# A change to a kernel

A Trainium2 kernel in raw Bass. Each change is traced through the code before it is run; then its result is given, and at the end why.

## The inputs

From the reference program:

~~~python
D_MODEL = 1024
BATCH = 1
SEQ = 256
DEPTH = 2
HEAD_DIM = 64
MIX_WIDTH = D_MODEL
A_HEADS = 4
DIFF_QK_DIM = HEAD_DIM // 2
DIFF_V_DIM = HEAD_DIM
B_HEADS = 6
C_HEADS = 6
DILATED_PATTERNS = ((128, 1), (512, 4), (2048, 16))
Q_BLOCK = 128
ROPE_THETA = 10000.0
D_FF = 2816
CONV_WIDTH = 3
NORM_EPS = 1e-6
SUBLN_EPS = 1e-5
FORGET_BIAS_INIT = 4.0
A_Q = A_HEADS * 2 * DIFF_QK_DIM
A_K = A_HEADS * 2 * DIFF_QK_DIM
A_V = A_HEADS * DIFF_V_DIM
B_W = B_HEADS * HEAD_DIM
C_W = C_HEADS * HEAD_DIM
IN_COLS = A_Q + A_K + A_V + 3 * B_W + 3 * C_W + C_HEADS
GRID_W = 64
EPS = 1e-6
NA_HEADS = 6
NA_WIN_H = 8
NA_WIN_W = 16
A_WIDTH = NA_HEADS * HEAD_DIM
MLA_HEADS = 6
MLA_Q_RANK = 256
MLA_KV_RANK = 128
MLA_NOPE = 64
MLA_ROPE = 32
MLA_QK = MLA_NOPE + MLA_ROPE
MLA_V = 64
B_WIDTH = MLA_HEADS * MLA_V
CONV_GROUPS = 4
CONV_CH = CONV_GROUPS * HEAD_DIM
CONV_W = 3
C_WIDTH = CONV_CH
D_MIX = A_WIDTH + B_WIDTH + C_WIDTH
IN_COLS_2 = sum(IN_SIZES)
N_EXPERTS = 16
EXPERT_FF = 1024
def setup_inputs(seed=0):
    out = dict(first_inputs(seed))
    for name, value in second_inputs(seed + 1).items():
        if name != "x":
            out[name + "_2"] = value
    return out
def setup_inputs(seed=0):
    import zlib
    import numpy as np
    out = dict(_drawn_inputs(seed))
    spreads = {}
    factors = {'g_attn': 3.952,
     'diff_lambda': 3.565,
     'subln_g': 5.825,
     'g_mlp': 3.276,
     'conv_b': 4.23,
     'q_norm_a_2': 3.117,
     'k_norm_a_2': 3.32,
     'cq_norm_2': 3.652,
     'q_norm_b_2': 3.806,
     'k_norm_b_2': 3.653,
     'b_router_2': 8.0}
    for name, (base, spread) in spreads.items():
        noise = np.random.default_rng([zlib.crc32(name.encode()), seed]).standard_normal(out[name].shape)
        drawn = base * np.exp(spread * noise) if base else spread * noise
        out[name] = jnp.asarray(drawn.astype(out[name].dtype))
    for name, factor in factors.items():
        out[name] = (out[name] * factor).astype(out[name].dtype)
    return out
~~~

## The kernel

This version passes the check below. Parts that the changes do not touch are left out, as marked.

~~~python
import math
from contextlib import ExitStack
import numpy as np
import concourse.bass as bass
from concourse import mybir
T, D, DEPTH = 256, 1024, 2
NK = D // 128
FF = 2816
NF = FF // 128
SLOT = 2064
RING_A = 6
NW = 5
# ... lines 13 to 17 left out
V_AT = {"A": 0, "B": 256, "C": 640}
VECS = [(0, v) for v in range(2, 6)] + [(1, v) for v in range(6)]
VEC_AT = {
    ("attention", 0): [((5, 6, 7, 8), (0, 2)), ((9, 10, 11, 12), (0, 3)), ((13, 15, 17, 18), (0, 4))],
    ("unit", 0): [((4, 5, 6, 7), (0, 5)), ((8, 9, 11, 12), (1, 0)), ((14, 16, 17, 18), (1, 1))],
# ... lines 23 to 28 stand in the diff
RING_B = 5
# ... lines 30 to 36 stand in the diff
        self.sem = lane.sem
class Sent:
    def __init__(self, sem, value):
        self.sem, self.value = sem, value
class Lane:
    def __init__(self, sem):
        self.sem, self.todo = sem, []
    def put(self, make, *after):
        tok = Token(self)
        self.todo.append((make, tuple(flat(after)), tok))
        return tok
    def dma(self, out, in_, sent, *after):
        self.todo.append((lambda e: e.dma_start(out, in_).then_inc(sent.sem, 16), after, None))
        return sent
    def emit(self, eng):
        seen = {}
        for make, after, tok in self.todo:
            for t in flat(after):
                if seen.get(id(t.sem), 0) < t.value:
# ... lines 56 to 70 left out
        for _, after, _ in lane.todo:
# ... lines 72 to 83 left out
        self.ap, self.free, self.taken, self.left = ap, [], False, 0
    def leave(self, *toks):
        Place.turns += 1
        self.free, self.taken, self.left = list(toks), False, Place.turns
# ... lines 88 to 90 left out
    def next(self):
        place = self.places[self.n % len(self.places)]
        assert not place.taken
        place.taken = True
        self.n += 1
        return place
class Pick(Turn):
    def next(self):
        place = min((p for p in self.places if not p.taken), key=lambda p: p.left)
        place.taken = True
        return place
# ... lines 102 to 107 left out
    def __init__(self, ap, sem, before=(), openings=None):
        self.ap, self.sem, self.count, self.before, self.openings = ap, sem, 0, before, openings
        self.at = -1.0
def build(nc, io, n1=DEPTH, n2=DEPTH):
# ... lines 112 to 114 left out
    with ctx:
        def sem(name):
            return ctx.enter_context(nc.semaphore(name))
        def keep(name, shape, dt=F32):
            return ctx.enter_context(nc.sbuf_tensor(name, shape, dt))
        pe, act, dve, pool, sp = lanes = [Lane(sem(f"s_{n}")) for n in ("pe", "act", "dve", "pool", "sp")]
        bank = [Place(ctx.enter_context(nc.psum_tensor(f"bank{i}", [128, 512], F32))[:, :]) for i in range(8)]
        psum = Pick(bank)
        X = keep("X", [128, NK, T])
# ... lines 124 to 128 left out
        both = keep("both", [128, 256])
        ident, ones = both[:, 0:128], both[:, 128:256]
# ... lines 131 to 144 left out
        got_both = act.dma(both[:, :], io["both"], Sent(s_both, 16))
# ... lines 146 to 152 left out
        steps, hooks = [], {}
        def misc(fn):
# ... lines 155 to 160 stand in the diff
            src = load.slot[:, off:off + n]
            hi, lo = place.ap[0][:, 0:n], place.ap[1][:, 0:n]
            a = act.put(lambda e: e.copy(hi, src), load.sent, place.free)
            b = dve.put(lambda e: e.tensor_tensor(lo, src, hi.bitcast(F32), ALU.subtract), a, load.sent)
            load.done.append(b)
            return [a, b]
        def run_steps(slots, wp, aside, split_before=()):
# ... lines 168 to 172 left out
            for i, load in enumerate(stream):
# ... lines 174 to 181 left out
                load.slot, load.sent = s.ap, Sent(s.sem, s.count)
# ... lines 183 to 222 left out
        def mm(out, lhsT, rhs, start, stop, *after, group=False):
            return pe.put(lambda e: e.matmul(out, lhsT, rhs, start=start, stop=stop, skip_group_check=group), *after)
        def squares(chunks, toks, turn=None):
            out = []
            for c, t in zip(chunks, toks):
                s = (turn or sq_turn).next()
                out.append((s, act.put(lambda e, c=c, s=s: e.activation(s.ap, c, AF.Square), t, s.free)))
            return out
        def rms(chunks, toks, b, ones_ap, width, e_col, sq=None):
            n = len(chunks)
            for k in range(n):
                s, q = sq[k] if sq else squares(chunks[k:k + 1], toks[k:k + 1])[0]
                m = mm(b.ap[:, 0:T], ones_ap, s.ap, k == 0, k == n - 1, q, got_both, b.free if k == 0 else None)
                s.leave(m)
            r = rs_turn.next()
            l = act.put(lambda e: e.activation(r.ap, b.ap[:, 0:T], AF.Ln, bias=eps[:, e_col:e_col + 1],
                                               scale=1.0 / width), m, r.free, set_eps)
            b.leave(l)
            return r, act.put(lambda e: e.activation(r.ap, r.ap, AF.Exp, scale=-0.5), l)
# ... lines 242 to 314 left out
        one = ExitStack()
        def tmp(name, shape, dt=F32):
            return one.enter_context(nc.sbuf_tensor(name, shape, dt))
        cst = tmp("cst", [128, C_END])
        V = tmp("V", [128, 2, 1024])
# ... lines 320 to 348 left out
        two = ExitStack()
        def tmp2(name, shape, dt=F32):
            return two.enter_context(nc.sbuf_tensor(name, shape, dt))
        shared = ExitStack()
        with shared:
            def tmp3(name, shape, dt=F32):
                return shared.enter_context(nc.sbuf_tensor(name, shape, dt))
            WH2 = tmp3("WH2", [128, 3, 1024], F32R)
            WL2 = tmp3("WL2", [128, 3, 1024], F32R)
# ... lines 358 to 365 stand in the diff
            CH = tmp3("CH", [128, 3, T], F32R)
            CL = tmp3("CL", [128, 3, T], F32R)
            Vm = tmp3("Vm", [128, 2, 384])
            tls = tmp3("tls", [128, 3, 512])
            rs2 = tmp3("rs2", [128, 2, 512])
# ... lines 371 to 391 left out
        cs2 = tmp2("cs2", [128, K_END])
        sm2 = tmp2("sm2", [128, DEPTH, Z_END])
        oraw = tmp2("oraw", [128, NK, T])
# ... lines 395 to 445 left out
        def spread():
# ... lines 447 to 459 left out
        def modulation(layer, v):
            sums = []
            def step(i):
                def part(got):
# ... lines 464 to 472 left out
                    if i == 3:
                        o, a = modc[:, layer, 8 * v:8 * v + 8], small[:, layer, S_BMOD + 8 * v:S_BMOD + 8 * v + 8]
                        mod_tok[layer][v] = dve.put(lambda e: e.tensor_tensor(o, o, a, ALU.add), sums, got_small)
                        if v in (1, 4):
                            gain = S_GATT if v == 1 else S_GMLP
                            a_tok[layer][v // 3] = dve.put(lambda e: e.scalar_tensor_tensor(
                                acol[:, layer, v // 3, :], o, 1.0, small[:, layer, gain:gain + 8], ALU.add, ALU.mult),
# ... lines 480 to 486 stand in the diff
        def lambdas(layer):
# ... lines 488 to 500 left out
        lam_tok = []
# ... lines 502 to 536 left out
        def layer_one(layer):
# ... lines 538 to 551 left out
            if layer == 0:
# ... lines 553 to 560 left out
                def start_0():
# ... lines 562 to 566 left out
                    sq = squares([X[:, k, :] for k in range(2)], x_tok)
                    for k in range(2, NK):
                        s1, q1 = squares([X[:, k, :]], [x_tok[k]])[0]
# ... lines 570 to 584 left out
                for k in range(NK):
                    def part(w, wt, k=k):
                        product_v(k, 0, w[0], wt[0])
                        if k + 1 < NK:
                            columns_0(k + 1)
                        return [product_v(k, 1, w[0], wt[0])]
# ... lines 591 to 594 left out
            else:
                extra = vectors("attention", 1)
# ... lines 597 to 599 left out
                for k in range(NK):
                    def part(w, wt, k=k):
                        product_v(k, 0, w[0], wt[0])
                        return [product_v(k, 1, w[0], wt[0])]
# ... lines 604 to 610 stand in the diff
                for c in range(2):
                    for n in range(3):
                        b, e = bank[2 + 3 * c + n], min(344 * n + 344, 1024)
                        o, i = V[:, c, 344 * n:e], b.ap[:, 0:e - 344 * n]
                        t = act.put(lambda e, o=o, i=i: e.copy(o, i), st["v", c, n], v_free)
# ... lines 616 to 622 left out
            def log_sigmoid():
# ... lines 624 to 627 left out
                tl = act.put(lambda e: e.activation(lg, ex, AF.Ln, bias=1.0), te)
# ... lines 629 to 633 left out
            def forget():
# ... lines 635 to 639 left out
                out = [act.put(lambda e: e.copy(RF[32:38, :], b.ap[32:38, 0:256]), m, z_RF, LF_free)]
                for h in range(6):
                    out.append(act.put(lambda e, h=h: e.activation(LF[0:6, h, :], b.ap[0:6, 0:256], AF.Copy,
# ... lines 643 to 653 stand in the diff
                q = {}
                def half(j):
# ... lines 656 to 670 left out
                def evac():
# ... lines 672 to 676 left out
                def rope():
                    raw, t1 = q["raw"], t1_turn.next()
# ... lines 679 to 681 left out
                    def two(ap):
                        return ap.rearrange("p (a t) -> p a t", a=2)
                    cos = cst[:, co:co + 256].unsqueeze(1).to_broadcast([128, 2, 256])
                    sin = cst[:, si:si + 256].unsqueeze(1).to_broadcast([128, 2, 256])
# ... lines 686 to 693 left out
                def scores(u):
# ... lines 695 to 713 left out
                def probs(h):
                    p_, w_, x = q["soft", h]
                    q["p", h] = p_, weigh(p_, w_, x)
                    w_.leave(*q["p", h][1])
                def second(h):
                    _, w0, x0 = q["soft", 2 * h]
                    p1, w1, x1 = q["soft", 2 * h + 1]
                    g = weigh(p1, w1, x1, lam[:, layer, 4:5], lam_tok[layer])
                    w1.leave(*g)
                    rec, den = w0.ap[:, 2, :], w0.ap[:, 1, :]
                    q["w", h] = g, dve.put(lambda e: e.reciprocal(rec, den), x0)
                def differ(h):
                    p0, w0, _ = q["soft", 2 * h]
                    p1 = q["soft", 2 * h + 1][0]
                    g, r = q["w", h]
                    out = []
                    for c, (at, n) in enumerate(((0, 128), (128, 256))):
                        out.append(dve.put(lambda e, c=c, at=at, n=n: e.scalar_tensor_tensor(
                            p0.ap[:, at:at + n], p0.ap[:, at:at + n], w0.ap[:, 2, c:c + 1], p1.ap[:, at:at + n],
                            ALU.mult, ALU.add), r, g[c]))
                    p1.leave(out[1])
                    w0.leave(out[1])
                    q["p", h] = p0, out
                def turn(h):
                    pl, pt_tok = q["p", h]
                    b, o = psum.next(), pt_turn.next()
                    for n, (src, dst) in enumerate(((0, 0), (128, 128), (256, 256))):
                        m = pe.put(lambda e, src=src, dst=dst: e.transpose(b.ap[:, dst:dst + 128],
                                                                           pl.ap[:, src:src + 128], ident),
                                   pt_tok, got_cst, b.free)
                    pl.leave(m)
                    t = act.put(lambda e: e.copy(o.ap, b.ap[:, 0:384]), m, o.free)
                    b.leave(t)
                    q["pt", h] = o, t
                def pv(h):
# ... lines 749 to 760 left out
                def square():
                    s = q["s"] = sq_turn.next()
                    q["sq"] = act.put(lambda e: e.activation(s.ap, q["ob"].ap[:, 0:T], AF.Square), q["o", 0], q["o", 1], s.free)
                def heads():
                    done = [q["o", 0], q["o", 1]]
                    o_b = q["ob"]
                    raw = o_b.ap[:, 0:T]
# ... lines 768 to 785 left out
                    if kind == "A":
                        f.leave(hi, lo)
                    else:
# ... lines 789 to 819 stand in the diff
            def residual(gate, key, accs):
                def fn(dc):
# ... lines 822 to 847 left out
            def project(k):
                def fn(w, wt):
                    if k == 0:
                        acc.extend(psum.next() for _ in range(4))
# ... lines 852 to 854 left out
                return [(oload[k // 2], 1024 * (k % 2), 1024)], fn
# ... lines 856 to 868 stand in the diff
            misc(norm2)
# ... lines 870 to 967 left out
            for j in range(2, NF):
                up_half(j, 0)
                up_half(j, 1)
# ... lines 971 to 977 stand in the diff
                    direct(v_halves[0][i][0], split_v(i))
            down_last()
            misc(give)
        for layer in range(n1):
            layer_one(layer)
        first_in, x_mm, x_end = {}, [], []
# ... lines 984 to 1007 left out
        ring_b = ring_a + [Slot(ringB[:, i, :], sem(f"s_rb{i}"), x_end) for i in range(RING_B)]
        guests = [[Slot(ap, sem(f"s_g{n}{i}"), (), []) for i, ap in enumerate(aps)] for n, aps in enumerate((
# ... lines 1010 to 1012 left out
        guest_end = []
        s_k2, s_z2 = sem("s_k2"), sem("s_z2")
        got_cs2, got_sm2 = Sent(s_k2, 16), Sent(s_z2, 16)
        tl_turn = Turn([Place(tls[:, i, :]) for i in range(3)])
        rs2_turn = Turn([Place(rs2[:, i, :]) for i in range(2)])
        rt_turn = Turn([Place(rt2[:, :])])
# ... lines 1019 to 1022 left out
        sqk_p = Place(sqk)
        xs_turn = Turn([Place(XS)])
        bm_free, vn_free, vm_free, kr_free, c_free, oraw_free = [], [], [], [], [], [[] for _ in range(NK)]
# ... lines 1026 to 1028 left out
        def halves(ap):
            return ap.rearrange("p (a t) -> p a t", a=2)
        def layer_two(layer):
            zm = sm2[:, layer, :]
            st = {}
            nb, ob = bank[2], bank[7]
            ab = Pick([bank[i] for i in (0, 1, 3, 4, 5, 6)])
# ... lines 1036 to 1040 left out
            def table(*got):
                out = []
                for i, (slot, sent) in enumerate(got):
                    src = slot[:, 0:1152].rearrange("p (r k) -> p r k", r=36)
                    nm = cs2[:, K_NM + 32 * i:K_NM + 32 * i + 32].unsqueeze(1).to_broadcast([128, 36, 32])
                    out.append(pool.put(lambda e, src=src, nm=nm, i=i: e.tensor_tensor(
                        BM[:, :, 32 * i:32 * i + 32], src, nm, ALU.add), sent, got_cs2, bm_free))
                st["bm"] = out
# ... lines 1049 to 1055 stand in the diff
                bm_free[:] = bm_free + guest_end
            misc(again)
            direct(bt, table)
# ... lines 1059 to 1065 left out
            for i in range(NK // 2):
                def part(w, wt, i=i):
                    for k in (2 * i, 2 * i + 1):
                        at = 416 * (k % 2)
                        for c in range(2):
                            b = bank[4 + c]
                            for n, (hs, a) in enumerate(((GH, 0), (GH, 1), (GL, 0))):
                                m = mm(b.ap[:, 0:416], hs[:, k, 128 * c:128 * c + 128], w[0][a][:, at:at + 416],
                                       k == 0 and n == 0, k == NK - 1 and n == 2, wt, h_tok[k], b.free if k == 0 else None)
                            st["v", c] = m
                    return [m]
                dense([v_halves[layer][i]], part)
            def values():
                out = []
                for c in range(2):
# ... lines 1081 to 1115 stand in the diff
                def fn(w, wt):
                    at = b_at(j)
                    for k in range(NK):
                        for n, (a, h) in enumerate(((0, GH), (0, GL), (1, GH))):
# ... lines 1120 to 1126 left out
            def two_chunks(load, keys):
                where = {}
                def b_at(j):
                    if j == 0:
                        where["b"] = ab.next()
                    return where["b"], 256 * j
# ... lines 1133 to 1142 stand in the diff
                def square():
                    b, m = st[keys[0]][0], st[keys[-1]][2]
                    s = w["s"] = tl_turn.next()
                    w["q"] = act.put(lambda e: e.activation(s.ap[:, 0:256 * n], b.ap[:, 0:256 * n], AF.Square), m, s.free)
                def scale():
# ... lines 1148 to 1154 left out
                    last, parts = [], []
# ... lines 1156 to 1203 left out
            def turn(q, h):
                p, g = q["p", h]
                b, o = ab.next(), ptb_turn.next()
                for c in range(2):
                    for kc in range(2):
                        m = pe.put(lambda e, c=c, kc=kc: e.transpose(
                            b.ap[:, 256 * kc + 128 * c:256 * kc + 128 * c + 128],
                            p.ap[:, 256 * c + 128 * kc:256 * c + 128 * kc + 128], ident), g[c], b.free)
                p.leave(m)
                t = act.put(lambda e: e.copy(o.ap, b.ap), m, o.free)
                b.leave(t)
                q["pt", h] = o, t
            def pv(q, h, Vt, v_tok, at, freed):
                o, t = q["pt", h]
                for kc in range(2):
                    m = mm(ob.ap[64 * h:64 * h + 64, 0:T], Vt[:, kc, at:at + 64], o.ap[:, 256 * kc:256 * kc + 256],
                           kc == 0, kc == 1, t, v_tok, ob.free)
                o.leave(m)
                q["o", h] = m
                if freed is not None:
                    freed[:] = [m]
            def keep_heads(q, c):
                t = dve.put(lambda e: e.tensor_copy(oraw[:, c, :], ob.ap[:, 0:T]), q["o", 0], q["o", 1], oraw_free[c])
                ob.leave(t)
                st["o", c] = t
            def near(i, at):
                q = {}
                def square():
                    b, _, m = st["ka", i]
                    tl = q["qk"] = tl_turn.next()
                    q["s"] = act.put(lambda e: e.activation(tl.ap, b.ap, AF.Square), m, tl.free)
                def norms():
                    b, _, m = st["ka", i]
                    tl, r, s = q["qk"], rs2_turn.next(), q["s"]
# ... lines 1238 to 1249 left out
                def scores(h):
                    b, tl = ab.next(), q["qk"]
                    r = slice(64 * h, 64 * h + 64)
                    for c in range(2):
                        m = mm(b.ap[:, 256 * c:256 * c + 256], tl.ap[r, 128 * c:128 * c + 128], tl.ap[r, 256:512], c == 0,
                               True, q["tok"], b.free, group=True)
# ... lines 1256 to 1268 stand in the diff
                    w, wt = w[0], wt[0]
                    bq, bk, bv = ab.next(), ab.next(), ab.next()
                    for h in range(2):
                        for k in range(2):
                            for n, (a, c) in enumerate(((0, CH), (0, CL), (1, CH))):
# ... lines 1274 to 1291 left out
                def squares2():
                    tl = q["q"] = tl_turn.next()
                    bq, bk = q["bq"], q["bk"]
                    q["s"] = act.put(lambda e: e.activation(tl.ap, bq.ap, AF.Square), q["m"], tl.free)
                    q["sk"] = act.put(lambda e: e.activation(sqk[0:64, :], bk.ap[0:64, :], AF.Square), q["m"], sqk_p.free,
                                      st["z"])
# ... lines 1298 to 1304 stand in the diff
                    l, x = put_rsqrt(r.ap, nb.ap, 96, [m, r.free], 0, eps[:, 3:4])
                    nb.leave(l)
                    t = dve.put(lambda e: e.scalar_tensor_tensor(tl.ap, b.ap, zm[:, Z_QB:Z_QB + 1], r.ap, ALU.mult, ALU.mult),
                                x, m, got_sm2)
                    r.leave(t)
                    b.leave(t)
                    q["qt"] = t
                def keys():
                    b, kb, m = q["bk"], q["kb"], q["mk"]
                    tl, r = tl_turn.next(), rs2_turn.next()
                    l, x = put_rsqrt(r.ap, kb.ap, 96, [m, r.free])
# ... lines 1316 to 1322 stand in the diff
                        kr_free[:] = [u]
                    r.leave(t, u)
                    b.leave(t)
# ... lines 1326 to 1338 stand in the diff
                def scores(h):
                    b, tq, tk = ab.next(), q["q"], q["k"]
                    for c in range(2):
                        m = mm(b.ap[:, 256 * c:256 * c + 256], tq.ap[0:96, 256 * h + 128 * c:256 * h + 128 * c + 128],
                               tk.ap[0:96, 256 * h:256 * h + 256], c == 0, True, q["qt"], q["kt"], b.free, group=True)
                    if h == 1:
                        tq.leave(m)
# ... lines 1346 to 1359 stand in the diff
                    b2, at2, m2 = st["cc", i]
                    hc, u = hc_turn.next(), t_turn.next()
                    x = act.put(lambda e: e.copy(hc.ap, b.ap[:, at:at + 256]), m2, hc.free,
# ... lines 1363 to 1385 left out
                return fn
# ... lines 1387 to 1396 stand in the diff
                        g = dve.put(lambda e, f=f, c=c: e.scalar_tensor_tensor(
                            f.ap, oraw[:, c, :], zm[:, Z_ON + c:Z_ON + c + 1], r.ap, ALU.mult, ALU.mult), t, f.free, got_sm2)
                        hi = act.put(lambda e, f=f, c=c: e.copy(hi_of[:, c, :], f.ap), g,
# ... lines 1400 to 1481 left out
            for at, n, args in ((1, 2, (0, 2, 256, Z_CQ)), (2, 1, (2, 1, 128, Z_CKV))):
                first, second = low(*args)
# ... lines 1484 to 1505 left out
            for at, args in ((n + 3, ([0, 1, 2], 384, CH, CL)), (n + 5, ([3, 4, 5], 384, GH, GL)),
                             (n + 6, ([6, 7], 256, GH, GL))):
                first, second = section(*args)
# ... lines 1509 to 1513 left out
            def opening(g, load):
                over = []
                for s in guests[g]:
                    s.openings.append((load, over))
                def fn():
                    over.extend(lane.todo[-1][2] for lane in (pe, act, dve, pool))
                return fn
# ... lines 1521 to 1530 stand in the diff
                t = dve.put(lambda e: e.tensor_copy(lgs, lb.ap[:, 0:T]), m, st["gw"])
# ... lines 1532 to 1540 left out
                def part(i):
                    return rtr[:, i, :].rearrange("p (c e) -> p c e", c=2)
                lg, af, ex, se, pos, key = (part(i) for i in range(6))
# ... lines 1544 to 1570 left out
                t0 = dve.put(lambda e: e.tensor_copy(a0, b.ap[0:16, 0:T]), m, r_free)
# ... lines 1572 to 1652 left out
                    def part(*got, k=k):
                        xs, xt = st["xs", g]
                        for n in range(4):
                            b = bank[n]
                            for e, (slot, sent) in enumerate(got):
                                m = mm(b.ap[32 * e:32 * e + 32, :], xs.ap[:, k, 32 * e:32 * e + 32],
                                       slot[:, 512 * n:512 * n + 512], k == 0, k == NK - 1, sent, xt[k // 4],
                                       b.free if k == 0 else None)
                        q["gu"] = m
                        if k == NK - 1:
                            xs.leave(m)
                        return m
# ... lines 1665 to 1697 left out
                    def part(*got):
                        for i, (f, n) in enumerate(cuts):
                            b = bank[4 + n]
                            for e, (slot, sent) in enumerate(got):
                                m = mm(b.ap[32 * e:32 * e + 32, :], HT[:, f, 32 * e:32 * e + 32],
                                       slot[:, 512 * i:512 * i + 512], f == 0, f == NK - 1, sent, q["ht"],
                                       b.free if f == 0 else None)
                            q["dn", n] = m
                        return m
# ... lines 1707 to 1764 left out
        for layer in range(n2):
            layer_two(layer)
        run_steps(ring_b + [s for g in guests for s in g], wp2, {RING_A: [(cs2[:, :], io["cs2"], got_cs2, x_end), (sm2[:, :, :], io["small2"], got_sm2, x_end)]},
                  v_split)
# ... lines 1769 to 1786 left out
def constants():
# ... lines 1788 to 1794 left out
    mult = ((d >= 0) & (d <= 128)) * 1.0 + ((d >= 0) & (d % 4 == 0)) + ((d >= 0) & (d % 16 == 0))
    mult = np.where(mult > 0, 8.0 * np.log(np.maximum(mult, 1.0)), BIG)
    c[:, C_MULT:C_MULT + 128], c[:, C_MULT + 128:C_MULT + 384] = mult[0:128, 0:128], mult[128:256]
    for dim, at_r, at_c, at_s in ((32, C_RA, C_CA, C_SA), (64, C_RB, C_CB, C_SB)):
        half = dim // 2
        inv = 1.0 / (10000.0 ** (np.arange(0, dim, 2, dtype=np.float32) / np.float32(dim)))
        ang = np.arange(T, dtype=np.float32)[:, None] * inv[None, :].astype(np.float32)
# ... lines 1802 to 1811 left out
def constants2():
    i = np.arange(128)
    c = np.zeros((128, K_END), np.float32)
    c[:, K_BLK:K_BLK + 128] = (i[:, None] // 64 == i[None, :] // 64) / 64.0
# ... lines 1816 to 1823 stand in the diff
    c[:, K_NM:K_NM + 64] = np.where((k >= start) & (k < start + 16), 0.0, BIG)
    c[:, K_IO:K_IO + 32] = np.arange(32) - 1000.0
    c[:, K_SEL:K_SEL + 16] = i[:, None] % 32 == np.arange(16)[None, :]
# ... lines 1827 to 1830 left out
def layout(a):
# ... lines 1832 to 1856 left out
    for kind, i in PAIRS:
        for at in (Q_AT[kind], K_AT[kind]):
# ... lines 1859 to 1866 left out
    f["cs2"] = constants2()
    z = np.zeros((128, DEPTH, Z_END), np.float32)
    z[:, :, Z_MIX:Z_MIX + 8] = columns(a["norm_mix_2"])
    z[:, :, Z_QA] = np.concatenate([a["q_norm_a_2"].T] * 2)
# ... lines 1871 to 1878 stand in the diff
    z[:, :, Z_BR:Z_BR + 16] = a["b_router_2"][None]
# ... lines 1880 to 1891 left out
    at = {"qa": 0, "ka": 384, "cq": 1152, "ckv": 1408, "hc": 1568, "bc": 1824, "cc": 2080}
# ... lines 1893 to 1895 left out
    for n, two in enumerate(pairs):
        for j, key in enumerate(two):
            if key:
                o = at[key[0]] + 128 * key[1]
                f["w_in2"][:, n, :, 1024 * j:1024 * j + 1024] = (
                    w[:, :, o:o + 128].reshape(DEPTH, NK, 128, 128).transpose(0, 2, 1, 3).reshape(DEPTH, 128, 1024))
    u = np.zeros((DEPTH, 128, 4, 896), np.float32)
# ... lines 1903 to 1910 stand in the diff
    f["w_u"] = np.ascontiguousarray(u.reshape(DEPTH, 128, 2, 1792).transpose(0, 2, 1, 3))
# ... lines 1912 to 1921 left out
def kernel(**inputs):
# ... lines 1923 to 1927 left out
    io = {n: nc.dram_tensor("d_" + n, v.shape, _mybir.dt.from_np(v.dtype), kind="ExternalInput").ap() for n, v in arrays.items()}
    io["out"] = nc.dram_tensor("out", (128, NK, T), _mybir.dt.float32, kind="ExternalOutput").ap()
# ... lines 1930 to 1933 left out
~~~

## The check

Each version is built for the chip and then run in the instruction-level simulator with its race detector on. The run must end, and the outputs must be finite and agree with the reference within bounds. A version can fail by a data race, a semaphore race, a deadlock, NaN or inf, wrong values, a read of memory that it has not written, or a refusal by the build. The simulator fills memory that was never written with NaN and refuses most reads of bytes that still belong to an earlier tile. The race detector takes semaphore waits and drains, with what follows from them, as order. Queue order serves between TensorE's matmuls and transposes, except in the row-tile case below; on another engine it does not order a compute instruction's write after an earlier compute instruction's read, whatever the distance. It also counts as data races, when nothing orders them, two engines on one PSUM bank and 32-partition quadrant, reads included; two matmuls from different row tiles of one tiling mode into one bank and quadrant; and two Pool instructions in which different Q7 cores both read or both write the same 16 partitions, the cores being counted from each operand's start partition. A wait on an engine's compute instruction covers its earlier compute instructions. Most reads of SBUF or PSUM bytes last written under another tensor's name are refused, padding included.

## Change 1, to the kernel above

~~~diff
--- before.py
+++ after.py
@@ -23,6 +23,13 @@
     ("attention", 1): [((-8, -6, -4, -2), (1, 2)), ((0, 2, 4, 6), (1, 3)), ((10, 12, 14, 16), (1, 4))],
     ("unit", 1): [((3, 5, 7, 9), (1, 5))],
 }
+PLACES = {
+    "A": (0.4, 1.4, 2.4, 2.4, 2.8, 3, 3.4, 3.4, 3.8, 4, 4.4, 5.4, 5.4, 6.4, 6.4, 7.4),
+    "B": (0.4, 1.4, 2.4, 2.4, 2.8, 2.8, 3.4, 3.4, 4.4, 4.4, 4.4),
+    "C": (0.4, 1.4, 1.4, 1.8, 1.8, 2.4, 2.4, 3.4, 3.4, 3.4),
+    "near": (0, 1, 2, 2, 3, 3, 4, 4, 4),
+    "latent": (0, 1, 1, 2, 3, 3, 4, 4, 5, 5, 5),
+}
 S_BMOD, S_GATT, S_GMLP, S_CW, S_CB, S_SUB, S_FB, S_LAM, S_END = 0, 48, 56, 64, 130, 152, 153, 159, 287
 C_BLK, C_RA, C_RB, C_MASK, C_MULT, C_CA, C_SA, C_CB, C_SB, C_U, C_END = (
     0, 128, 256, 384, 768, 1152, 1408, 1664, 1920, 2176, 2432)
@@ -30,7 +37,7 @@
 NE, CAP, GRP = 16, 32, 4
 Z_MIX, Z_QA, Z_KA, Z_CQ, Z_CKV, Z_QB, Z_KB, Z_CW, Z_ON, Z_FFN, Z_BR, Z_WR, Z_END = (
     0, 8, 9, 10, 12, 13, 14, 15, 21, 29, 37, 53, 181)
-K_BLK, K_RM, K_SU, K_COS, K_SIN, K_NM, K_IO, K_SEL, K_END = 0, 128, 256, 384, 640, 896, 960, 992, 1008
+K_BLK, K_96, K_SU, K_COS, K_SIN, K_NM, K_IO, K_SEL, K_END = 0, 128, 256, 384, 640, 896, 960, 992, 1008
 class Token:
     def __init__(self, lane):
         self.lane, self.marked, self.value = lane, False, 0
@@ -155,6 +162,14 @@
             steps.append(("misc", [], fn))
         def dense(halves, fn, hold=False):
             steps.append(("hold" if hold else "dense", halves, fn))
+        def between(fill, late):
+            late.sort(key=lambda task: task[0])
+            for n, (halves, fn) in enumerate(fill):
+                dense(halves, fn)
+                while late and late[0][0] < n + 1:
+                    task = late.pop(0)[1]
+                    direct(*task) if isinstance(task, tuple) else misc(task)
+            assert not late
         def direct(load, fn):
             steps.append(("direct", [(l, 0, l.n) for l in (load if isinstance(load, list) else [load])], fn))
         def split(load, off, n, place):
@@ -358,8 +373,8 @@
             GH = tmp3("GH", [128, NK, T], F32R)
             GL = tmp3("GL", [128, NK, T], F32R)
             BM = tmp3("BM", [128, 36, 64])
-            Vn = tmp3("Vn", [128, 2, 416])
-            kr = tmp3("kr", [128, 2, T])
+            Vn = tmp3("Vn", [128, 2, 448])
+            kr = tmp3("kr", [128, T])
             sqk = tmp3("sqk", [128, 512])
             rt2 = tmp3("rt2", [128, 512])
             hcs = tmp3("hcs", [128, T])
@@ -480,7 +495,7 @@
                                 mod_tok[layer][v], got_small)
                     return t
                 load = Load(io["w_vec"][VECS.index((layer, v)), i], 2048)
-                return lambda: direct(load, part)
+                return load, part
             return [step(i) for i in range(4)]
         def vectors(part, layer):
             return [(at, fn) for places, which in VEC_AT[part, layer] for at, fn in zip(places, modulation(*which))]
@@ -604,7 +619,7 @@
                     dense([(vload[k // 2], 1030 * (k % 2), 1030)], part)
                     for at, part in extra:
                         if at == k - NK:
-                            part()
+                            direct(*part)
             z, a, ng, ex, mn, lg = (lf[:, i, :, :] for i in range(6))
             def values():
                 out, st["z"] = [], []
@@ -643,11 +658,17 @@
                                                                    scale=ident[0:6, h:h + 1]), m, got_LF, LF_free))
                 b.leave(out[0], out[-1])
                 st["LF"] = out + [got_RF]
-            first, late, last = {}, {8: [log_sigmoid], 10: [forget]}, {}
+            late = []
+            def due(at, *fns):
+                late.extend((at, fn) for fn in fns)
+            for at, part in extra:
+                if at >= 0:
+                    due(at, part)
             if layer == 0:
-                late[1] = [spread]
-            if layer == 0:
-                first[1] = [lambda: lam_tok.extend(lambdas(i) for i in range(n1))]
+                due(1, lambda: lam_tok.extend(lambdas(i) for i in range(n1)))
+                due(1.4, spread)
+            due(8.4, log_sigmoid)
+            due(10.4, forget)
             def pair(p):
                 kind, i = PAIRS[p]
                 load = Load(io["w_qk"][layer, p], 2048)
@@ -789,31 +810,17 @@
                         o_b.leave(hi, lo)
                     o_tok[p] = [hi, lo]
                 at = 2 * p + 1
-                def due(n, *fns):
-                    late.setdefault(at + n, []).extend(fns)
-                two = range(2)
                 if kind == "A":
-                    due(0, evac)
-                    due(1, rope)
-                    due(2, lambda: scores(0), lambda: scores(1))
-                    last.setdefault(at + 2, []).append(lambda: second(0))
-                    due(3, lambda: scores(2), lambda: scores(3))
-                    first.setdefault(at + 3, []).append(lambda: differ(0))
-                    last.setdefault(at + 3, []).append(lambda: second(1))
-                    due(4, lambda: turn(0))
-                    first.setdefault(at + 4, []).append(lambda: differ(1))
-                    due(5, lambda: pv(0), lambda: turn(1))
-                    due(6, lambda: pv(1), square)
-                    due(7, heads)
+                    tasks = [evac, rope, lambda: scores(0), lambda: scores(1), lambda: second(0), lambda: differ(0),
+                             lambda: scores(2), lambda: scores(3), lambda: second(1), lambda: differ(1), lambda: turn(0),
+                             lambda: pv(0), lambda: turn(1), lambda: pv(1), square, heads]
                 else:
-                    n = 0 if kind == "C" else 1
-                    due(0, evac)
-                    if kind == "B":
-                        due(1, rope)
-                    due(n + 1, lambda: scores(0), lambda: scores(1))
-                    last.setdefault(at + n + 1, []).extend([lambda: probs(0), lambda: probs(1)])
-                    due(n + 2, lambda: turn(0), lambda: turn(1))
-                    due(n + 3, lambda: pv(0), lambda: pv(1), heads)
+                    tasks = [evac, rope, lambda: scores(0), lambda: scores(1), lambda: probs(0), lambda: probs(1),
+                             lambda: turn(0), lambda: turn(1), lambda: pv(0), lambda: pv(1), heads]
+                    if kind == "C":
+                        del tasks[1]
+                for n, task in zip(PLACES[kind], tasks):
+                    due(at + n, task)
                 return [half(0), half(1)]
             acc = []
             oload = [Load(io["w_out"][layer, s], 2048) for s in range(4)]
@@ -856,13 +863,7 @@
             fill = [h for p in range(8) for h in pair(p)] + [project(k) for k in range(NK - 2)]
             fill.append(([(oload[3], 0, 1024), (oload[3], 1024, 1024)],
                          lambda w, wt: close(acc, closing, "out", 0, NK - 1, w, wt)))
-            for n, (halves, fn) in enumerate(fill):
-                dense(halves, fn)
-                for at, part in extra:
-                    if at == n:
-                        part()
-                for task in first.get(n, []) + late.get(n, []) + last.get(n, []):
-                    misc(task)
+            between(fill, late)
             def norm2():
                 r, t = closing.rstd()
                 modulated(r, t, acol[:, layer, 1, :], mc[:, 24:32], [a_tok[layer][1], mod_tok[layer][1]], HH, HL)
@@ -971,7 +972,7 @@
                 unit(j)
                 for at, part in more:
                     if at == j:
-                        part()
+                        direct(*part)
                 down_half(j - 2)
                 if layer == n1 - 1 and j in (NF - 9, NF - 7, NF - 5):
                     i = (j - NF + 9) // 2
@@ -1049,7 +1050,7 @@
                 return out
             def again():
                 z = st["z"] = []
-                for o in (sqk[:, :], kr[:, :, :]):
+                for o in (sqk[:, :],):
                     z.append(pool.put(lambda e, o=o: e.memset(o, 0.0), guest_end, x_end))
                 for p in wp2:
                     p.free = list(flat([p.free])) + guest_end
@@ -1081,35 +1082,32 @@
                     b = bank[4 + c]
                     t = act.put(lambda e, b=b, c=c: e.copy(Vn[:, c, 0:384], b.ap[:, 0:384]), st["v", c], vn_free, guest_end, x_end)
                     u = act.put(lambda e, b=b, c=c: e.copy(Vn[:, c, 384:416], b.ap[:, 384:416]), st["v", c], vn_free, guest_end, x_end)
-                    b.leave(t, u)
-                    out += [t, u]
+                    v = [act.put(lambda e, b=b, c=c, i=i: e.copy(Vn[:, c, 416 + 16 * i:432 + 16 * i],
+                                                                 b.ap[:, 400 - 16 * i:416 - 16 * i]), st["v", c], vn_free,
+                                 guest_end, x_end) for i in range(2)]
+                    b.leave(t, u, v)
+                    out += [t, u, v]
                 st["V"] = out
             misc(values)
             def rotary_key():
-                b = ab.next()
+                b = st["kb"] = ab.next()
                 for c in range(2):
-                    m = pe.put(lambda e, c=c: e.transpose(b.ap[0:96, 128 * c:128 * c + 128], Vn[:, c, 320:416], ident),
+                    m = pe.put(lambda e, c=c: e.transpose(b.ap[:, 128 * c:128 * c + 128], Vn[:, c, 320:448], ident),
                                st["V"], got_both, b.free)
                 r = slice(64, 96)
-                raw, g = b.ap[r, 0:T], kr[r, 0, :]
-                s = [act.put(lambda e, i=i: e.activation(sqk[r, 256 * i:256 * i + 256], raw, AF.Square), m, sqk_p.free, st["z"])
-                     for i in range(2)]
-                gt = dve.put(lambda e: e.tensor_scalar(g, raw, zm[r, Z_KB:Z_KB + 1], None, ALU.mult), s, got_sm2, kr_free,
-                             st["z"])
-                b.leave(gt)
-                st["krsq"] = s
-                st["kg"] = gt
+                st["krsq"] = [act.put(lambda e, i=i: e.activation(sqk[r, 256 * i:256 * i + 256], b.ap[r, 0:T], AF.Square), m,
+                                      sqk_p.free, st["z"]) for i in range(2)]
+                st["km"] = m
             def rotary_turn():
-                r = slice(64, 96)
-                g, o, gt = kr[r, 0, :], kr[r, 1, :], st["kg"]
-                b2 = ab.next()
-                m = mm(b2.ap[:, 0:T], cs2[:, K_RM:K_RM + 128], kr[:, 0, :], True, True, gt, got_cs2, b2.free)
-                u = rt_turn.next()
-                t0 = dve.put(lambda e: e.tensor_tensor(o, g, cs2[r, K_COS:K_COS + T], ALU.mult), gt, kr_free, got_cs2)
-                t1 = dve.put(lambda e: e.tensor_tensor(u.ap[r, 0:T], b2.ap[r, 0:T], cs2[r, K_SIN:K_SIN + T], ALU.mult),
-                             m, u.free)
-                b2.leave(t1)
-                t2 = dve.put(lambda e: e.tensor_tensor(o, o, u.ap[r, 0:T], ALU.add), t0, t1)
+                r, x = slice(64, 96), slice(96, 128)
+                b, u = st["kb"], rt_turn.next()
+                after = [st["km"], st["krsq"], got_sm2, got_cs2]
+                t0 = dve.put(lambda e: e.scalar_tensor_tensor(kr[r, :], b.ap[r, 0:T], zm[r, Z_KB:Z_KB + 1],
+                                                              cs2[r, K_COS:K_COS + T], ALU.mult, ALU.mult), after, kr_free)
+                t1 = dve.put(lambda e: e.scalar_tensor_tensor(u.ap[r, 0:T], b.ap[x, 0:T], zm[x, Z_KB:Z_KB + 1],
+                                                              cs2[x, K_SIN:K_SIN + T], ALU.mult, ALU.mult), after, u.free)
+                b.leave(t1)
+                t2 = dve.put(lambda e: e.tensor_tensor(kr[r, :], kr[r, :], u.ap[r, 0:T], ALU.add), t0, t1)
                 u.leave(t2)
                 st["kr"] = [t2]
             def chunk(load, j, key, b_at):
@@ -1133,10 +1131,9 @@
                 return [chunk(load, j, key, b_at) for j, key in enumerate(keys)]
             wl = [Load(io["w_in2"][layer, i][:, 0:n], n) for i, n in enumerate((2048, 1024, 2048, 2048, 2048, 2048, 2048, 2048))]
             ul = [Load(io["w_u"][layer, i][:, 0:n], n) for i, n in ((0, 1792), (1, 896))]
-            late = {}
-            fill = []
-            def due(n, *fns):
-                late.setdefault(n, []).extend(fns)
+            late, fill = [], []
+            def due(at, *fns):
+                late.extend((at, fn) for fn in fns)
             def low(first, n, width, gain):
                 keys = [("cq", 0), ("cq", 1)] if n == 2 else [("ckv", 0)]
                 w = {}
@@ -1256,13 +1253,12 @@
                     if h == 1:
                         tl.leave(m)
                     q["p", h] = softmax(b, m, 2 * i + h, True)
-                due(at, square)
-                due(at + 1, norms)
-                due(at + 2, lambda: scores(0), lambda: scores(1))
-                due(at + 3, lambda: turn(q, 0), lambda: turn(q, 1))
                 last = vn_free if i == 2 else None
-                due(at + 4, lambda: pv(q, 0, Vn, st["V"], 128 * i, None), lambda: pv(q, 1, Vn, st["V"], 128 * i + 64, last),
-                    lambda: keep_heads(q, i))
+                for n, task in zip(PLACES["near"], (
+                        square, norms, lambda: scores(0), lambda: scores(1), lambda: turn(q, 0), lambda: turn(q, 1),
+                        lambda: pv(q, 0, Vn, st["V"], 128 * i, None), lambda: pv(q, 1, Vn, st["V"], 128 * i + 64, last),
+                        lambda: keep_heads(q, i))):
+                    due(at + n, task)
             def latent(i, at):
                 q = {}
                 def fn(w, wt):
@@ -1298,7 +1294,7 @@
                 def queries():
                     b, tl = q["bq"], q["q"]
                     r = rs2_turn.next()
-                    m = mm(nb.ap, ones, tl.ap, True, True, q["s"], got_both, nb.free)
+                    m = mm(nb.ap, cs2[:, K_96:K_96 + 128], tl.ap, True, True, q["s"], got_cs2, nb.free)
                     kb = q["kb"] = ab.next()
                     q["mk"] = mm(kb.ap, ones, sqk[:, :], True, True, q["sk"], st["krsq"], kb.free)
                     sqk_p.leave(q["mk"])
@@ -1316,7 +1312,7 @@
                     kb.leave(l)
                     t = dve.put(lambda e: e.scalar_tensor_tensor(tl.ap[0:64, :], b.ap[0:64, :], zm[0:64, Z_KB:Z_KB + 1],
                                                                  r.ap[0:64, :], ALU.mult, ALU.mult), x, tl.free, got_sm2)
-                    krb = kr[64:96, 1, :].unsqueeze(1).to_broadcast([32, 2, T])
+                    krb = kr[64:96, :].unsqueeze(1).to_broadcast([32, 2, T])
                     u = dve.put(lambda e: e.tensor_tensor(halves(tl.ap[64:96, :]), halves(r.ap[64:96, :]), krb, ALU.mult),
                                 x, tl.free, st["kr"])
                     if i == 2:
@@ -1326,13 +1322,13 @@
                     q["k"], q["kt"] = tl, [t, u]
                 def rope():
                     tl, u = q["q"], rt_turn.next()
-                    r = slice(64, 96)
-                    m = mm(nb.ap, cs2[:, K_RM:K_RM + 128], tl.ap, True, True, q["qt"], got_cs2, nb.free)
+                    r, x = slice(64, 96), slice(96, 128)
                     cos = cs2[r, K_COS:K_COS + T].unsqueeze(1).to_broadcast([32, 2, T])
-                    sin = cs2[r, K_SIN:K_SIN + T].unsqueeze(1).to_broadcast([32, 2, T])
-                    a = dve.put(lambda e: e.tensor_tensor(halves(u.ap[r, :]), halves(nb.ap[r, :]), sin, ALU.mult), m, u.free)
-                    nb.leave(a)
-                    c = pool.put(lambda e: e.tensor_tensor(halves(tl.ap[r, :]), halves(tl.ap[r, :]), cos, ALU.mult), m)
+                    sin = cs2[x, K_SIN:K_SIN + T].unsqueeze(1).to_broadcast([32, 2, T])
+                    a = dve.put(lambda e: e.tensor_tensor(halves(u.ap[r, :]), halves(tl.ap[x, :]), sin, ALU.mult), q["qt"],
+                                got_cs2, u.free)
+                    c = dve.put(lambda e: e.tensor_tensor(halves(tl.ap[r, :]), halves(tl.ap[r, :]), cos, ALU.mult), q["qt"],
+                                 got_cs2)
                     t = dve.put(lambda e: e.tensor_tensor(tl.ap[r, :], tl.ap[r, :], u.ap[r, :], ALU.add), a, c)
                     u.leave(t)
                     q["qt"] = [q["qt"], t]
@@ -1346,14 +1342,12 @@
                         tk.leave(m)
                     q["p", h] = softmax(b, m, h, False)
                 fill.append(([(ul[i // 2], 896 * (i % 2), 896)], fn))
-                due(at, squares2)
-                due(at + 1, queries, keys)
-                due(at + 2, rope)
-                due(at + 3, lambda: scores(0), lambda: scores(1))
-                due(at + 4, lambda: turn(q, 0), lambda: turn(q, 1))
                 last = vm_free if i == 2 else None
-                due(at + 5, lambda: pv(q, 0, Vm, q["v"], 128 * i, None), lambda: pv(q, 1, Vm, q["v"], 128 * i + 64, last),
-                    lambda: keep_heads(q, 3 + i))
+                for n, task in zip(PLACES["latent"], (
+                        squares2, queries, keys, rope, lambda: scores(0), lambda: scores(1), lambda: turn(q, 0),
+                        lambda: turn(q, 1), lambda: pv(q, 0, Vm, q["v"], 128 * i, None),
+                        lambda: pv(q, 1, Vm, q["v"], 128 * i + 64, last), lambda: keep_heads(q, 3 + i))):
+                    due(at + n, task)
             def conv_u(i):
                 def fn():
                     b, at, _ = st["hc", i]
@@ -1387,10 +1381,15 @@
             def section(cs, width, hi_of, lo_of):
                 w = {}
                 def square():
-                    w["sq"] = squares([oraw[:, c, :] for c in cs], [st["o", c] for c in cs])
+                    sq = squares([oraw[:, c, :] for c in cs], [st["o", c] for c in cs])
+                    (s, t), rest = sq[0], sq[1:]
+                    for s1, q in rest:
+                        t = dve.put(lambda e, s1=s1: e.tensor_tensor(s.ap, s.ap, s1.ap, ALU.add), t, q)
+                        s1.leave(t)
+                    w["sq"] = [(s, t)]
                 def scale():
                     b = ab.next()
-                    r, t = rms([oraw[:, c, :] for c in cs], None, b, ones, width, 0, w["sq"])
+                    r, t = rms([oraw[:, 0, :]], None, b, ones, width, 0, w["sq"])
                     last, parts = [], []
                     for c in cs:
                         f = hf_turn.next()
@@ -1521,10 +1520,7 @@
             due(n + 5, opening(0, oload[0]))
             due(n + 8, opening(1, oload[1]))
             due(n + 12, opening(2, oload[3]))
-            for i, (hv, fn) in enumerate(fill):
-                dense(hv, fn)
-                for task in late.get(i, []):
-                    misc(task)
+            between(fill, late)
             def router():
                 rr = rtr[:, 7, 0:2]
                 lb, m = st["logits"], st["lg"]
@@ -1816,8 +1812,9 @@
     inv = 10000.0 ** (-np.arange(16, dtype=np.float32) / np.float32(16))
     ang = np.arange(T, dtype=np.float32)[None, :] * inv[:, None].astype(np.float32)
     for j in range(32):
-        c[64 + j, K_COS:K_COS + T], c[64 + j, K_SIN:K_SIN + T] = np.cos(ang[j % 16]), np.sin(ang[j % 16])
-        c[64 + (j + 16) % 32, K_RM + 64 + j] = -1.0 if j < 16 else 1.0
+        c[64 + j, K_COS:K_COS + T] = np.cos(ang[j % 16])
+        c[96 + j, K_SIN:K_SIN + T] = (-1.0 if j < 16 else 1.0) * np.sin(ang[j % 16])
+    c[0:96, K_96:K_96 + 128] = 1.0
     c[:, K_SU:K_SU + 128] = i[:, None] < i[None, :]
     start = np.clip(i % 64 - 8, 0, 48)[:, None]
     k = np.arange(64)[None, :]
@@ -1871,8 +1868,9 @@
     z[:, :, Z_KA] = np.concatenate([a["k_norm_a_2"].T] * 2)
     z[:, :, Z_CQ:Z_CQ + 2] = columns(a["cq_norm_2"])
     z[:, :, Z_CKV:Z_CKV + 1] = columns(a["ckv_norm_2"])
-    z[0:96, :, Z_QB] = a["q_norm_b_2"].T
-    z[0:96, :, Z_KB] = a["k_norm_b_2"].T
+    swap = np.concatenate([np.arange(96), np.arange(80, 96), np.arange(64, 80)])
+    z[:, :, Z_QB] = a["q_norm_b_2"].T[swap]
+    z[:, :, Z_KB] = a["k_norm_b_2"].T[swap]
     z[:, :, Z_CW:Z_CW + 6] = columns(a["conv_w_2"]).reshape(128, DEPTH, 6)
     z[:, :, Z_ON:Z_ON + 8] = columns(a["out_norm_2"])
     z[:, :, Z_FFN:Z_FFN + 8] = columns(a["norm_ffn_2"])
@@ -1903,8 +1901,8 @@
     for p in range(3):
         for h in range(2):
             for k in range(2):
-                u[:, :, p, 256 * k + 128 * h:256 * k + 128 * h + 96] = (
-                    a["w_uq_2"][:, 128 * k:128 * k + 128, 96 * (2 * p + h):96 * (2 * p + h) + 96])
+                u[:, :, p, 256 * k + 128 * h:256 * k + 128 * h + 128] = (
+                    a["w_uq_2"][:, 128 * k:128 * k + 128, 96 * (2 * p + h) + swap])
             o = 128 * (2 * p + h)
             u[:, :, p, 512 + 128 * h:512 + 128 * h + 64] = a["w_ukv_2"][:, :, o:o + 64]
             u[:, :, p, 768 + 64 * h:768 + 64 * h + 64] = a["w_ukv_2"][:, :, o + 64:o + 128]
~~~

### Trace

1. The hunks in order.
- `PLACES`: offset lists of 16, 11, 10, 9 and 11 entries.
- `K_RM` becomes `K_96`, same columns 128:256.
- `between` replaces two loops.
- `Vn` 416→448 columns, `kr` [128,2,T]→[128,T].
- `modulation` returns `(load, part)`, with three call sites changed.
- Layer one's `first/late/last` become one list.
- `again` zeroes only `sqk`.
- `values` adds 32 swapped columns.
- `rotary_key` and `rotary_turn` are rewritten, with one PSUM bank held across both.
- `near` and `latent` take their places from the table.
- `queries` uses `K_96`; `keys` indexes the new `kr`.
- `rope` drops its matmul and its Pool op.
- `section` sums squares on DVE.
- Host tables: cos, signed sin at row 96, `K_96`, swapped gains, swapped `w_uq_2` columns.

2. Does `between` keep the old order? It emits tasks with key below n+1 after dense n. For kind A the old lists were evac 0, rope 1, scores 2, second(0) as last at 2, differ(0) as first at 3, and so on. The new offsets 0.4, 1.4, 2.4, 2.4, 2.8, 3, 3.4, 3.4, 3.8, 4, 4.4, 5.4, 5.4, 6.4, 6.4, 7.4 reproduce it: integer keys are "first", .4 "late", .8 "last". There are 16 tasks for A, 11 for B, and 10 for C after `del tasks[1]`. Inside an integer key, `extra` is appended before the differs, as before. The sort is stable.

3. Can float sums split equal keys? At 17.4, only 15+2.4 of the last pair arises, so nothing can split there. At 5.4, 3+2.4 ties and the upper, even candidate equals the literal. At 1.4, 1+0.4 ties and lands on 1.4, so `spread` still precedes evac. At x.8 between 8 and 16, 2.8's tie goes to the even upper value, which 1.8's sum also reaches. No order changes.

4. Does `assert not late` fire? The first layer has 16+6+1 = 23 fills. The last pair has at = 15, and the largest offset gives 22.4 < 23. The extras reach 18. In layer two the keys are integers in the old call order. A key past the end would formerly have been dropped, and the dropped work would include needed tasks such as `opening(2, ...)`. The fill count itself is partly in left-out lines.

5. `modulation`: who unpacks the pair? `direct(*part)` stands in the `extra` loop and the `more` loop, and `isinstance(task, tuple)` handles the rest. `part` in `due(at, part)` is a value, not a late-bound name. Other callers, if any, are in left-out lines.

6. `values`: for i=0, columns 416:432 come from 400:416; for i=1, 432:448 come from 384:400. The halves are swapped and each copy waits `st["v", c]`, `vn_free`, `guest_end`, `x_end`. `Vn` grows 256 bytes per partition and `kr` shrinks 1024, so space falls. The list `v` makes `b.leave(t, u, v)` nested. `flat` is left out; existing arguments such as `[m, r.free]` are already nested lists.

7. `rotary_key` transposes `Vn[:, c, 320:448]`, 128×128, into `b.ap[:, 128c:...]`. Every input column 320..447 is written by step 6 and awaited through `st["V"]`. Rows 64:96 hold the rotary key, rows 96:128 its swap. ACT squares rows 64:96 after `m`.

8. Does DVE collide with ACT on that bank? `after` in `rotary_turn` contains `st["krsq"]`, so both ACT reads finish before t0 and t1. `b.leave(t1)` comes after t0 on the same engine, and a wait on t1 covers t0. The bank stays taken between the two tasks, one more of `ab`'s six. The placement of these tasks is in left-out lines, so occupancy cannot be counted exactly.

9. Operand legality there: t0 reads PSUM at 64, pointer scalar `zm` at 64 and `cs2` at 64. t1 reads PSUM at 96, `zm` and `cs2` at 96, and writes `u` at 64. There is one PSUM tensor each, and the SBUF inputs share a quadrant, which the Trainium skill's VectorE page asks for. t2 has both inputs at 64.

10. `kr` is no longer zeroed. Who reads unwritten bytes? The old reader of all 128 rows was the `K_RM` matmul, now gone. `keys` reads `kr[64:96, :]`, fully written by t0 and t2, and waits `st["kr"]`. The lost `st["z"]` wait returns through krsq, which waits it, so `guest_end` and `x_end` still precede t0. For the next layer `kr_free` is the i=2 key product, which covers the earlier DVE reads.

11. The arithmetic of the rotation: old `K_RM` gave −g[j+16] for j<16 and +g[j−16] otherwise. New row 96+j holds element 64+(j+16)%32 with its own gain through `swap`, times a sine with −1 for j<16. These are identical. The sum `kr + u` is the old t2.

12. Query side: `swap` has 128 entries, so the `u` assignment is (DEPTH,128,128) on both sides, at 256k+128h up to 512. Rows 96:128 of `bq` now carry nonzero values. Would the norm count them twice? `c[0:96, K_96:K_96 + 128] = 1.0` leaves rows 96:128 zero in the stationary operand, so the mean is still over 96. The key norm uses `ones` on `sqk`, whose rows 96:128 stay zeroed by the memset. The wait changed from `got_both` to `got_cs2`, matching the operand.

13. `rope`: a reads `tl[96:128]` and the sine at 96, writing `u[64:96]`. c reads `tl[64:96]` and cosine at 64, writing in place. Both wait `q["qt"]`, the full-tile product. c's write does not touch a's rows. The final add waits a and c. PE's read of the squares in `tl` was awaited by `t` through `m`. `scores` reads only `0:96`, with `q["qt"]` holding both tokens. The removed matmul takes its `nb` claim and release with it; the chain through `nb.leave(l)` remains.

14. `opening` takes `pool.todo[-1][2]`. With rope's Pool op gone the last entry may be an earlier one, but Pool then has no later work to cover. Which entry it is depends on left-out lines.

15. `section`: for chunks 0,1,2, s0 gets s0+s1 waiting both ACT tokens, then s0+s2 waiting the previous add and s2's token. Each `s1.leave(t)` follows its read. `rms` gets n=1 with start and stop true; `toks=None` is untouched because `sq` is given. `s.leave(m)` frees the last place. The same number of places is taken at once as before. The sum over all partitions is unchanged, divided by `width`.

16. Weighing: no printed line gives a fault. The remaining exposure is bank occupancy while `st["kb"]` is held, the depth `flat` handles, and old names in left-out lines. The riskiest new access is DVE's read of the transposed key's bank next to ACT's squares, closed by `after = [st["km"], st["krsq"], got_sm2, got_cs2]`. The forecast is a pass.

Verdict before the run: it passes the check (chance of passing: 84 in 100).

### Result

The version passed the check.

## Why change 1 passed

A near version failed with a data race:

~~~text
RaceCondition: Serialization hazard (Pool instruction with Q7 core 4 reading SBUF partitions 64-79 then Pool instruction with Q7 core 0 reading SBUF partitions 64-79): the earlier instruction is Pool instruction #99 and engine Pool is only synchronized with Pool instructions through #95 when the current instruction issues; two Q7 cores both reading, or both writing, the same 16 SBUF partitions at the same time can corrupt data and hang the Pool engine (seen on trn2 hardware). Make the Pool engine wait for the earlier instruction's completion before it issues the current one.
Earlier instruction:
[cut]
~~~

From that version to this one:

~~~diff
--- before.py
+++ after.py
@@ -1328,5 +1328,5 @@
                     a = dve.put(lambda e: e.tensor_tensor(halves(u.ap[r, :]), halves(tl.ap[x, :]), sin, ALU.mult), q["qt"],
                                 got_cs2, u.free)
-                    c = pool.put(lambda e: e.tensor_tensor(halves(tl.ap[r, :]), halves(tl.ap[r, :]), cos, ALU.mult), q["qt"],
+                    c = dve.put(lambda e: e.tensor_tensor(halves(tl.ap[r, :]), halves(tl.ap[r, :]), cos, ALU.mult), q["qt"],
                                  got_cs2)
                     t = dve.put(lambda e: e.tensor_tensor(tl.ap[r, :], tl.ap[r, :], u.ap[r, :], ALU.add), a, c)
~~~

The easiest place to break is the in-place cosine product in `rope`, on `tl.ap[r, :]` with `r = slice(64, 96)`. A Pool instruction whose operand starts at partition 64 gives partitions 64-79 to core 0. One that starts at 0 gives them to core 4.

The near version kept this product on Pool, waiting only for `q["qt"]` and `got_cs2`. Its message names the pair of accesses: core 4 reading 64-79 in Pool instruction #99, then core 0 reading the same partitions, with Pool synchronized only through #95. The second is this product: its operands start at 64, so core 0 has 64-79, and moving that one line off Pool removed the race. What #99 is, the cut message does not show.

The deciding rule comes from the check's statement and the message. The GPSIMD page agrees that consecutive Pool instructions are no barrier between cores.

The version that passes writes `c = dve.put(...)`, so no Pool instruction is left in `rope`. `t` waits for both `a` and `c`.

In the passing kernel before the change, the product stood on Pool too, but waited for the matmul `m`. A wait on `m` also covers earlier TensorE instructions and what they had waited for, likely including the Pool work; the exact chain is partly in left-out lines. Removing that matmul removed that order.

On a chip. No chip run of this version is shown, and a pass in the simulator leaves that open.

The trace in hindsight. The forecast was right. Steps 9 to 13 carry the pass: written rows for every new read, the swapped rotation, the 96-row norm and the waits of `rope`. Step 13 checks the rows and waits of both products without naming their engine, and the trace never asks why the product left Pool, so the Q7 core hazard goes unnamed. Steps 1 and 14 note only that the Pool op of `rope` is gone. Steps 4, 5, 6, 8 and 14 rested partly on left-out lines: fill count, other callers of `modulation`, the depth `flat` handles, bank occupancy and the last Pool entry. The pass settles these for the simulator: `assert not late` holds, nested tokens are accepted and the held bank fits.

To carry over. When a change removes an instruction that a Pool operation waited for, check whether that wait also ordered earlier Pool instructions. Count the Q7 cores from each operand's start partition, since starts of 0 and 64 put different cores on partitions 64-79.
